# A change to a kernel

A Trainium2 kernel in raw Bass. Each change is traced through the code before it is run; then its result is given, and at the end why.

## The inputs

From the reference program:

~~~python
D_MODEL = 1024
BATCH = 1
SEQ = 512
DEPTH = 1
SSD_EXPAND = 2
SSD_D_INNER = SSD_EXPAND * D_MODEL
SSD_HEAD_DIM = 64
SSD_HEADS = SSD_D_INNER // SSD_HEAD_DIM
SSD_GROUPS = 4
SSD_HEADS_PER_GROUP = SSD_HEADS // SSD_GROUPS
SSD_STATE = 128
SSD_CONV = 4
SSD_CHUNK = 128
SSD_BC = SSD_GROUPS * SSD_STATE
SSD_XBC = SSD_D_INNER + 2 * SSD_BC
SSD_IN = SSD_D_INNER + SSD_XBC + SSD_HEADS
SGU_WIDTH = D_MODEL
SGU_GROUPS = 8
SGU_GROUP_DIM = SGU_WIDTH // SGU_GROUPS
SGU_CHUNK = 128
SGU_IN = 2 * SGU_WIDTH
N_BRANCH = 2
GATE_IN = N_BRANCH * D_MODEL
IN_COLS = SSD_IN + SGU_IN + GATE_IN
MIX_WIDTH = SSD_D_INNER + SGU_WIDTH
D_FF = 2816
FFN_CONV = 3
NORM_EPS = 1e-6
LN_EPS = 1e-5
kernel_name = "hybrid_ssd_sgu_convffn_block"
~~~

The reference program's inputs, by name, type and shape:

~~~text
x: float32 [1, 512, 1024]
norm1_w: float32 [1, 1024]
w_in: float32 [1, 1024, 9248]
b_gate: float32 [1, 2048]
conv_a_w: float32 [1, 4, 3072]
conv_a_b: float32 [1, 3072]
dt_bias: float32 [1, 32]
a_log: float32 [1, 32]
d_skip: float32 [1, 32]
ssd_norm_w: float32 [1, 2048]
uv_b: float32 [1, 2048]
v_ln_w: float32 [1, 1024]
v_ln_b: float32 [1, 1024]
w_spatial: float32 [1, 8, 128, 128]
b_spatial: float32 [1, 8, 128]
w_branch: float32 [1, 3072, 1024]
w_out: float32 [1, 1024, 1024]
norm2_w: float32 [1, 1024]
w_up: float32 [1, 1024, 5632]
conv_f_w: float32 [1, 3, 5632]
conv_f_b: float32 [1, 5632]
w_down: float32 [1, 2816, 1024]
final_norm_w: float32 [1024]
~~~

## The kernel

This version passes the check below. Parts that the changes do not touch are left out, as marked.

~~~python
from contextlib import ExitStack, contextmanager
import concourse.bass as bass
from concourse import mybir
F32 = mybir.dt.float32
F32R = mybir.dt.float32r
BF16 = mybir.dt.bfloat16
ALU = mybir.AluOpType
ACT = mybir.ActivationFunctionType
P = 128
W = 512
D = 1024
S = 512
NT = S // P
KD = D // P
DI = 2048
NH = 32
HD = 64
NG = 4
HG = NH // NG
SG = 8
FF = 2816
KF = FF // P
FC = KF // 2
NORM_EPS, LN_EPS = 1e-6, 1e-5
# ... lines 25 to 27 left out
Q_B, Q_C, Q_X0, Q_Z, Q_V, Q_U, Q_GB, Q_PB, Q_GA, Q_PA, Q_WO, Q_UP = 0, 1, 2, 3, 10, 12, 14, 16, 18, 20, 24, 26
Q_DOWN = Q_UP + FC
UNITS = 4 * Q_DOWN + KF
J_PAR, J_N1, J_DT, J_CUM, J_TOT, J_PART = 0, 1, 9, 10, 11, 12
J_SSD, SSD_JOBS = 16, 24
# ... lines 33 to 40 left out
A_HEAD = (2, 3, 4, 5, 6, 7, 8, 9)
A_XS = (10, 11, 12, 13)
A_YD, A_OFF, A_ST = (14, 16, 19, 22), (None, 17, 20, 23), (15, 18, 21, None)
C_CAW, C_CAB, C_N1, C_N2, C_SN, C_BS, C_CFB, C_CF2, C_CF0 = 0, 96, 120, 128, 136, 152, 160, 204, 256
class Steps:
    def __init__(self, eng, sem):
        self.eng, self.sem, self.base, self.k = eng, sem, 0, 0
    def mark(self, ins):
        ins.then_inc(self.sem, 1)
        self.k += 1
        return self.base + self.k
    def wait(self, value):
        self.eng.wait_ge(self.sem, value)
    def link(self, ins):
        self.wait(self.mark(ins))
    @contextmanager
    def loop(self, n, per):
        base = self.base + self.k
        with self.eng.Fori(0, n) as i:
            self.base, self.k = base + i * per, 0
            yield i
            assert self.k == per, f"steps of the body: {self.k}, not {per}"
        self.base, self.k = base + n * per, 0
def hybrid_block(nc, x, norm1_w, w_in, b_gate, conv_a_w, conv_a_b, dt_bias, a_log, d_skip,
                 ssd_norm_w, uv_b, v_ln_w, v_ln_b, w_spatial, b_spatial, w_branch, w_out,
                 norm2_w, w_up, conv_f_w, conv_f_b, w_down, final_norm_w, out):
    ds = bass.ds
# ... lines 68 to 74 left out
    with ExitStack() as ctx:
        def sb(name, shape, dt=F32, where=ctx):
            return where.enter_context(nc.sbuf_tensor(name, shape, dt))
        def sem(name):
            return ctx.enter_context(nc.semaphore(name))
        raw = sb("raw", [P, 2, 2, W])
        whi = sb("whi", [P, 4, 2, W], F32R)
        wlo = sb("wlo", [P, 4, 2, W], F32R)
        t1h = sb("t1h", [P, KD, S], F32R)
        t1l = sb("t1l", [P, KD, S], F32R)
        ident = sb("ident", [P, P])
        tri = sb("tri", [P, P])
        par = sb("par", [P, 344])
        convx = sb("convx", [P, 2, W + 4])
        rst = sb("rst", [P, 4 * NT])
# ... lines 90 to 99 stand in the diff
        prow = sb("prow", [P, 3, P], where=s0)
        s0.close()
        s1 = ExitStack()
        yy = sb("yy", [P, NT, DI], where=s1)
        s2 = ExitStack()
        bf = sb("bf", [P, NG, S], where=s2)
        cf = sb("cf", [P, NG, S], where=s2)
# ... lines 107 to 111 left out
        dif = sb("dif", [P, 2, NT, P], where=s2)
# ... lines 113 to 119 left out
        conv1 = sb("conv1", [P, 2, W], where=s2)
# ... lines 121 to 123 left out
        acum = sb("acum", [P, NT, NH], where=s2)
# ... lines 125 to 152 left out
        mg = sb("mg", [P, NT, D], where=s3)
# ... lines 154 to 168 left out
        conv2 = sb("conv2", [P, 4, W])
# ... lines 170 to 175 left out
        acc = ctx.enter_context(nc.psum_tensor("acc", [P, NT, W], F32))
        aux = ctx.enter_context(nc.psum_tensor("aux", [P, 4, W], F32))
# ... lines 178 to 182 left out
        acc_free = sem("acc_free")
        aux_ready = sem("aux_ready")
        aux_free = sem("aux_free")
# ... lines 186 to 188 left out
        prow_in = sem("prow_in")
# ... lines 190 to 196 left out
        squares = sem("squares")
        msq_ready = sem("msq_ready")
        rst_ready = sem("rst_ready")
        normed = sem("normed")
# ... lines 201 to 212 left out
        silu_ready = sem("silu_ready")
        cur_ready = sem("cur_ready")
        exp_ready = sem("exp_ready")
# ... lines 216 to 221 left out
        y_ready = sem("y_ready")
# ... lines 223 to 229 left out
        flo = sem("flo")
        fsilu = sem("fsilu")
        fconv = sem("fconv")
        fprod = sem("fprod")
# ... lines 234 to 239 left out
        T_X, T_UP = 8, 8 + 4 * NG
        block = ctx.enter_context(nc.Block())
        @block.sync
        def _(sp):
            def unit(q, p, halves):
                if not (isinstance(q, int) and 4 * q + p < 2):
                    sp.wait_ge(lo_ready, 4 * q + p - 1)
                for dst, src in halves:
                    sp.dma_start(dst, src).then_inc(loaded[p % 2], 16)
            def chunk(q, view, k0, col):
                for p in range(4):
# ... lines 251 to 256 stand in the diff
            with sp.Fori(0, NG - 1) as j:
                chunk(Q_Z + 2 * j, win_v, 0, Z0 + j * W)
                chunk(Q_Z + 1 + 2 * j, win_v, 0, X0 + W + j * W)
            chunk(Q_Z + 2 * (NG - 1), win_v, 0, Z0 + (NG - 1) * W)
            row = lambda a: a.rearrange("l n -> (l n)").partition_broadcast(P)
            sp.wait_ge(cur_ready, 2 * NG)
            sp.dma_start(uvb[:, :], row(uv_b)).then_inc(rows_in, 16)
            sp.dma_start(lnw[:, :], row(v_ln_w)).then_inc(rows_in, 16)
            sp.dma_start(lnb[:, :], row(v_ln_b)).then_inc(rows_in, 16)
# ... lines 266 to 293 left out
        def _(pool):
            st = Steps(pool, pool_steps)
            def lo(q, p):
                n = 4 * q + p
                pool.wait_ge(hi_ready, n + 1)
                nc.gpsimd.tensor_tensor(wlo[:, p, :, :], raw[:, p % 2, :, :], whi[:, p, :, :].bitcast(F32),
                                        ALU.subtract).then_inc(lo_ready, 1)
            n_root = [0]
            def root(i, lo=0, hi=NT):
                n_root[0] += 1
                pool.wait_ge(msq_ready, n_root[0])
                cut = slice(i * NT + lo, i * NT + hi)
                nc.gpsimd.tensor_tensor(rst[:, cut], msq[:, cut], minus_half[:, lo:hi], ALU.pow).then_inc(rst_ready, 1)
            for t, v in ((ident, 0.0), (tri, 1.0), (ones, 1.0), (convx, 0.0)):
                nc.gpsimd.memset(t[:], v).then_inc(consts, 1)
            nc.gpsimd.memset(minus_half[:, :], -0.5).then_inc(y_ready, 1)
            pool.wait_ge(y_ready, 1)
            pool.wait_ge(consts, 4)
            nc.gpsimd.affine_select(out=ident[:, :], in_=ident[:, :], compare_op=ALU.not_equal, fill=1.0,
# ... lines 313 to 319 stand in the diff
            for i in range(3):
                nc.gpsimd.affine_select(out=sel[:, :, :], in_=sel[:, :, :], compare_op=ALU.not_equal,
# ... lines 322 to 328 stand in the diff
                qz = Q_Z + 2 * j
                lo(qz + 1, 0)
                lo(qz + 1, 1)
                lo(qz + 1, 2)
                lo(qz + 1, 3)
                for c in range(NT):
                    g8 = ds(j * HG, HG)
                    if c < 3:
                        pool.wait_ge(xdt_ready, 4 * j + c + 1)
                        pool.wait_ge(aux_ready, J_SSD + SSD_JOBS * j + (A_ST[c - 1] + 1 if c else 0))
# ... lines 339 to 342 left out
                    if c in (1, 2):
# ... lines 344 to 346 left out
                        nc.gpsimd.tensor_tensor(sv, sv, etot[:, c, g8].unsqueeze(2).to_broadcast([P, HG, HD]),
                                                ALU.mult).then_inc(state_dec, 1)
                    if c:
                        pool.wait_ge(yt_ready, 3 * j + c)
                    else:
                        pool.wait_ge(aux_free, J_SSD + SSD_JOBS * j + A_YD[0] + 1)
                    pool.wait_ge(acc_free, 4 * qz + c + 1)
                    nc.gpsimd.tensor_tensor(yy[:, c, ds(j * W, W)], yt[:, :], zs[:, c, :],
                                            ALU.mult).then_inc(y_ready, 1)
                    lo(qz + 2, c)
            with pool.Fori(0, NG - 1) as j:
                group(j)
# ... lines 359 to 365 stand in the diff
                if t == 0:
                    pool.wait_ge(rows_in, 48)
# ... lines 368 to 373 stand in the diff
            root(3)
            with pool.Fori(0, FC - 1) as i:
                for p in range(4):
                    lo(Q_UP + 1 + i, p)
            for n in range(KF):
                lo(Q_DOWN + n // 4, n % 4)
            for t in range(NT):
                root(0, t, t + 1)
        @block.scalar
        def _(act):
            st = Steps(act, act_steps)
# ... lines 385 to 401 left out
            def conv_in(a, f, tile):
                act.wait_ge(acc_ready, 4 * a + f + 1)
                if not (isinstance(tile, int) and tile < 2):
                    act.wait_ge(conv_ready, tile - 1)
                nc.scalar.activation(convx[:, f % 2, 3:3 + W], acc[:, f, :], ACT.Copy).then_inc(acc_free, 1)
            def conv_silu(f, tile, dst):
                act.wait_ge(conv_ready, tile + 1)
                nc.scalar.activation(dst, conv1[:, f % 2, :], ACT.Silu).then_inc(silu_ready, 1)
            def conv_chunk(a, tile, dst, between):
                hi(a + 1, 0)
                hi(a + 1, 1)
                hi(a + 1, 2)
# ... lines 414 to 438 stand in the diff
                nc.scalar.activation(xn[:, t, :], xr[:, t, :], ACT.Square,
                                     accum_out=ssq[:, t:t + 1]).then_inc(squares, 1)
            act.dma_start(wdt[:, :, :], win_v[:, :, DT0:DT0 + NH]).then_inc(wdt_in, 16)
            act.dma_start(small[:, 0, :], dt_bias.rearrange("l n -> (l n)").partition_broadcast(P)).then_inc(small_in, 16)
# ... lines 443 to 450 stand in the diff
                if k in (3, 5, 7):
                    hi(Q_B, (k - 1) // 2)
            act.wait_ge(wdt_in, 16)
            nc.scalar.activation(wdth[:, :, :], wdt[:, :, :], ACT.Copy).then_inc(wdt_hi, 1)
            nothing = lambda where: None
            def decay_tables(where):
                if where == 0:
                    act.wait_ge(consts, 11)
                    act.wait_ge(aux_free, J_CUM + 1)
                    nc.scalar.activation(eac[:, :, :], acum[:, :, :], ACT.Exp).then_inc(cum_exp, 1)
                    act.wait_ge(cum_ready, 1)
                    nc.scalar.activation(etot[:, :, :], etot[:, :, :], ACT.Exp).then_inc(cum_exp, 1)
                    nc.scalar.activation(dsd[:, :, :], dsd[:, :, :], ACT.Exp).then_inc(cum_exp, 1)
# ... lines 464 to 469 stand in the diff
            conv_chunk(Q_B, 0, lambda f: bf[:, f, :], nothing)
            act.wait_ge(dt_pre, 1)
            nc.scalar.activation(dex[:, :, :], du[:, :, :], ACT.Exp).then_inc(dt_exp, 1)
            act.wait_ge(small_in, 48)
            st.link(nc.scalar.activation(small[:, 1, :], small[:, 1, :], ACT.Exp))
            act.wait_ge(dt_one, 1)
# ... lines 476 to 501 stand in the diff
                    if t == 0:
# ... lines 503 to 514 stand in the diff
                        current(j + 1, 0)
# ... lines 516 to 529 stand in the diff
                nc.scalar.activation(cut, cut, func).then_inc(done, 1)
            def activated(q, i, dst, func, done):
                for p in range(3):
                    hi(q + 1, p)
                for t in range(NT):
                    activate(q, t, i, dst, func, done)
                    if t == 2:
                        hi(q + 1, 3)
            GELU = ACT.Gelu_apprx_tanh
# ... lines 539 to 544 stand in the diff
            split_yb = lambda *ks: [aux_split(J_YB + k, t2h[:, k, :]) for k in ks]
            hi(Q_GB + 2, 0)
            hi(Q_GB + 2, 1)
            split_yb(0, 1)
# ... lines 549 to 595 left out
            for t in range(NT):
                act.wait_ge(acc_free, 4 * (Q_WO + 1) + t + 1)
                nc.scalar.activation(hn[:, t, :], hh[:, t, :], ACT.Square,
                                     accum_out=ssq[:, NT + t:NT + t + 1]).then_inc(squares, 1)
            def ffn(i, first=False):
# ... lines 601 to 612 left out
                for f in range(2):
                    act.wait_ge(fprod, 2 * i + f + 1)
                    nc.scalar.activation(fth[:, ds(2 * i + f, 1), :], conv2[:, 2 + f, :].unsqueeze(1),
                                         ACT.Copy).then_inc(fhi, 1)
            ffn(0, first=True)
            act.preload_act_table(ACT.Silu)
            with act.Fori(0, FC - 1) as i:
                ffn(i + 1)
            for n in range(4, KF):
# ... lines 622 to 628 stand in the diff
        def _(dve):
            st = Steps(dve, dve_steps)
            V = nc.vector
            tok = lambda ap: ap.unsqueeze(1).to_broadcast([P, NT, NH])
            v4 = lambda ap: ap.rearrange("p (t n) -> p t n", t=4)
            vh = lambda ap: ap.rearrange("p (h d) -> p h d", h=HG)
            heads = lambda ap: ap.unsqueeze(2).to_broadcast([P, HG, HD])
            flat = lambda ap: ap.rearrange("p t n -> p (t n)")
            causal = tri[:, :].unsqueeze(1).to_broadcast([P, 4, P])
            n_root = [0]
            def rsqrt(i, src, n, eps, wait=True):
                V.tensor_scalar(msq[:, i * NT:(i + 1) * NT], src, 1.0 / n, eps, ALU.mult,
                                ALU.add).then_inc(msq_ready, 1)
# ... lines 642 to 683 stand in the diff
            V.tensor_tensor(dpre[:, :, :], bank3(J_DT), tok(small[:, 0, :]), ALU.add).then_inc(aux_free, 1)
            dve.wait_ge(aux_free, J_DT + 1)
            V.scalar_tensor_tensor(du[:, :, :], dpre[:, :, :], -1.0, dpre[:, :, :], ALU.mult,
                                   ALU.min).then_inc(dt_pre, 1)
            dve.wait_ge(dt_exp, 1)
            V.tensor_scalar(du[:, :, :], dex[:, :, :], 1.0, None, ALU.add).then_inc(dt_one, 1)
            dve.wait_ge(dt_one, 1)
            st.link(V.scalar_tensor_tensor(dex[:, :, :], du[:, :, :], 1.0, dex[:, :, :], ALU.subtract, ALU.subtract))
            st.link(V.reciprocal(adt[:, :, :], du[:, :, :]))
# ... lines 693 to 702 left out
            src = acum[:, :, :].rearrange("p t (g h) -> p (t g) h", g=NG)
            for i in range(2):
                st.link(V.tensor_copy(parb[:, :, :], src))
                st.link(V.tensor_copy(part[:, :, i, :], parb[:, :, :]))
                ins = V.tensor_tensor(part[:, :, 2, :], src, part[:, :, i, :], ALU.subtract)
                if i == 0:
                    st.link(ins)
                    src = part[:, :, 2, :]
            ins.then_inc(part_ready, 1)
            dve.wait_ge(aux_ready, J_TOT + 1)
# ... lines 713 to 722 stand in the diff
                bank = lambda k: aux[:, (J_SSD + k) % 4, :]
                g8 = ds(HG * j, HG)
                def exponent(h):
# ... lines 726 to 734 stand in the diff
                def tokens(c):
                    dve.wait_ge(aux_ready, base + A_XS[c] + 1)
                    V.tensor_tensor(vh(xdt[:, c, :]), vh(bank(A_XS[c])), heads(dt[:, c, g8]),
                                    ALU.mult).then_inc(xdt_ready, 1)
                    V.tensor_tensor(vh(dx[:, c, :]), vh(bank(A_XS[c])), heads(small[:, 2, g8]),
                                    ALU.mult).then_inc(aux_free, 1)
                dve.wait_ge(aux_ready, base + A_BT + 1)
                V.tensor_copy(bt[:, :, :], v4(bank(A_BT))).then_inc(aux_free, 1)
                dve.wait_ge(aux_ready, base + A_CB + 1)
                V.tensor_tensor(cbm[:, :, :], v4(bank(A_CB)), causal, ALU.mult).then_inc(aux_free, 1)
# ... lines 745 to 754 left out
            def ssd_chunk(j, c):
                base = J_SSD + SSD_JOBS * j
                bank = lambda k: aux[:, (J_SSD + k) % 4, :]
# ... lines 758 to 761 left out
                if c:
# ... lines 763 to 766 left out
                    dve.wait_ge(aux_free, base + A_OFF[c] + 1)
                    V.tensor_tensor(yt[:, :], yt[:, :], dx[:, c, :], ALU.add).then_inc(yt_ready, 1)
                if c < NT - 1:
                    dve.wait_ge(aux_ready, base + A_ST[c] + 1)
                    if c:
                        dve.wait_ge(state_dec, 2 * j + c)
                        V.tensor_tensor(state[:, :], bank(A_ST[c]), state[:, :], ALU.add).then_inc(aux_free, 1)
                    else:
                        V.tensor_copy(state[:, :], bank(A_ST[c])).then_inc(aux_free, 1)
            with st.loop(NG - 1, 12) as j:
# ... lines 777 to 785 stand in the diff
            def biased(a, i, dst, bias, col):
                for t in range(NT):
                    dve.wait_ge(acc_ready, 4 * a + t + 1)
                    V.tensor_tensor(dst[:, t, ds(i * W, W)], acc[:, t, :], bias[:, ds(col + i * W, W)],
                                    ALU.add).then_inc(acc_free, 1)
            dve.wait_ge(rows_in, 48)
# ... lines 792 to 800 stand in the diff
                                ALU.mult).then_inc(aux_free, 1)
            for t in range(NT):
                dve.wait_ge(uv_act, NT + t + 1)
                for i in range(2):
                    last = st.mark(V.bn_stats(bns[:, t, i, :], vv[:, t, i * W:(i + 1) * W]))
                st.wait(last)
                st.link(V.bn_aggr(bna[:, t, :], bns[:, t, :, :].rearrange("p a b -> p (a b)")))
            rsqrt(2, bna[:, :, 1], 1, LN_EPS)
            for t in range(NT):
# ... lines 810 to 815 stand in the diff
            for g in range(SG):
                dve.wait_ge(aux_ready, J_MIX + g + 1)
                ug = uu[:, :, g * P:(g + 1) * P]
                V.scalar_tensor_tensor(ug, v4(aux[:, (J_MIX + g) % 4, :]), par[:, C_BS + g:C_BS + g + 1], ug,
                                       ALU.add, ALU.mult).then_inc(aux_free, 1)
            dve.wait_ge(gate_rows_in, 16)
            biased(Q_GB, 0, mg, bgt, D)
# ... lines 823 to 869 left out
            def residual(a, c, *tiles):
                for t in tiles or range(NT):
                    dve.wait_ge(acc_ready, 4 * a + t + 1)
                    cut = slice(c * W, (c + 1) * W)
                    V.tensor_tensor(hh[:, t, cut], acc[:, t, :], hh[:, t, cut], ALU.add).then_inc(acc_free, 1)
            dve.wait_ge(xr_again, 16)
            residual(Q_WO, 0)
            on_channels = lambda k: transposed(J_N2 + k, t1l[:, k, :], t1h[:, k, :], par[:, C_N2 + k:C_N2 + k + 1])
            for k in range(4):
                on_channels(k)
# ... lines 880 to 886 stand in the diff
                ins = V.tensor_scalar(diag[:, t * P:(t + 1) * P], ident[:, :], rst[:, 3 * NT + t:3 * NT + t + 1], None,
                                      ALU.mult)
            ins.then_inc(diag_ready, 1)
            dve.wait_ge(aux_ready, J_RB + 1)
            V.tensor_copy(rbc[:, :], aux[:, J_RB % 4, :]).then_inc(aux_free, 1)
            dve.wait_ge(aux_free, J_RB + 1)
            def ffn(i):
                a, tile = Q_UP + i, T_UP + 4 * i
                def scaled(f):
                    if f >= 2:
                        dve.wait_ge(conv_ready, tile + f - 1)
                    dve.wait_ge(acc_ready, 4 * a + f + 1)
# ... lines 899 to 923 stand in the diff
                    V.tensor_tensor(ftl[:, ds(2 * i + f, 1), :], conv2[:, 2 + f, :].unsqueeze(1),
                                    fth[:, ds(2 * i + f, 1), :].bitcast(F32), ALU.subtract).then_inc(flo, 1)
            ffn(0)
            with st.loop(FC - 1, 8) as i:
                ffn(i + 1)
            residual(Q_DOWN, 0)
            dve.wait_ge(fnw_in, 16)
# ... lines 931 to 940 stand in the diff
            MM = nc.tensor.matmul
            def unit(n, slot, first, last, a, acts, ks, kind, at=None):
                pe.wait_ge(lo_ready, n + 1)
                ah, al = acts
                for t in range(4):
                    if first and not (isinstance(a, int) and a == 0):
                        pe.wait_ge(acc_free, 4 * a + t - 3)
                    for r, k in enumerate(ks):
                        for i, (w, x) in enumerate(((whi, ah), (whi, al), (wlo, ah))):
                            flags = dict(start=first and r == 0 and i == 0, stop=last and r == 1 and i == 2)
                            if kind == "tokens":
                                ins = MM(acc[:, t, :], x[:, k, t * P:(t + 1) * P], w[:, slot, r, :], **flags)
                            elif kind == "channels":
                                ins = MM(acc[:, t, :], w[:, slot, r, t * P:(t + 1) * P], x[:, k, :], **flags)
                            else:
                                ins = MM(acc[:, t, :], w[:, slot, t // 2, r * 256 + t % 2 * P:r * 256 + t % 2 * P + P],
# ... lines 957 to 967 left out
            def job(n, k=None):
                if not (isinstance(n, int) and n < 4):
                    pe.wait_ge(aux_free, n - 3)
                return aux[:, (n if k is None else k) % 4, :]
            def turn(n, src, last_inc=aux_ready):
                bank = job(n)
                for t in range(NT):
                    ins = nc.tensor.transpose(bank[:, t * P:(t + 1) * P], src(t), ident[:, :])
                ins.then_inc(aux_ready, 1)
            t1, t2 = (t1h, t1l), (t2h, t2l)
            pe.wait_ge(consts, 6)
            pe.wait_ge(prow_in, 9 * 16)
# ... lines 980 to 987 stand in the diff
                    pe.wait_ge(wdt_lo, 1)
                    bank = job(J_DT)
                    for t in range(NT):
                        for k in range(KD):
                            for i, (x, w) in enumerate(((t1h, wdth), (t1l, wdth), (t1h, wdtl))):
                                ins = MM(bank[:, t * NH:(t + 1) * NH], x[:, k, t * P:(t + 1) * P], w[:, k, :],
                                         start=k == 0 and i == 0, stop=k == KD - 1 and i == 2)
                    ins.then_inc(aux_ready, 1)
            gemm(Q_B, Q_B, t1, "channels", raw_dt, parts=J_N1)
# ... lines 997 to 1002 left out
            def parts_over(p):
                if p == 0:
                    pe.wait_ge(part_ready, 1)
                    for g in range(NG):
                        bank = job(J_PART + g)
                        for t in range(NT):
                            ins = nc.tensor.transpose(bank[0:3 * HG, t * P:(t + 1) * P],
# ... lines 1010 to 1015 left out
            def decays(j):
                base = J_SSD + SSD_JOBS * j
                bank = lambda k: job(base + k, J_SSD + k)
# ... lines 1019 to 1021 left out
                def tokens(c):
                    b = bank(A_XS[c])
                    for f in range(4):
                        ins = nc.tensor.transpose(b[:, f * P:(f + 1) * P], xf[:, f, c * P:(c + 1) * P], ident[:, :])
                    ins.then_inc(aux_ready, 1)
                def between(p):
                    if p == 0:
                        pe.wait_ge(cur_ready, 2 * j + 2)
                        b = bank(A_BT)
                        for c in range(NT):
                            ins = nc.tensor.transpose(b[:, c * P:(c + 1) * P], bcur[:, c * P:(c + 1) * P], ident[:, :])
                        ins.then_inc(aux_ready, 1)
                        b = bank(A_CB)
                        for c in range(NT):
                            cc = slice(c * P, (c + 1) * P)
                            ins = MM(b[:, cc], bcur[:, cc], ccur[:, cc], start=True, stop=True)
                        ins.then_inc(aux_ready, 1)
                        head(0)
                        head(1)
                    elif p == 1:
                        for h in (2, 3, 4, 5):
                            head(h)
# ... lines 1044 to 1055 stand in the diff
                bank = lambda k: job(base + k, J_SSD + k)
                def between(c):
                    if c == 0:
                        pe.wait_ge(m_ready, HG * j + HG)
                        pe.wait_ge(xdt_ready, NT * j + NT)
                    b = bank(A_YD[c])
                    for h in range(HG):
                        cut = slice(h * HD, (h + 1) * HD)
                        ins = MM(b[:, cut], mm[:, h, c, :], xdt[:, c, cut], start=True, stop=True)
                    ins.then_inc(aux_ready, 1)
# ... lines 1066 to 1077 left out
            last = chunks(NG - 1)
# ... lines 1079 to 1145 left out
            for t in range(4):
                for n in range(KF - 4, KF):
                    if t == 0:
                        pe.wait_ge(lo_ready, 4 * Q_DOWN + n + 1)
                    for r in range(2):
                        k = 2 * (n - half) + r
                        for i, (w, x) in enumerate(((whi, fth), (whi, ftl), (wlo, fth))):
                            ins = MM(acc[:, t, :], x[:, k, t * P:(t + 1) * P], w[:, n % 4, r, :], start=False,
# ... lines 1154 to 1172 left out
~~~

## The check

Each version is built for the chip and then run in the instruction-level simulator with its race detector on. The run must end, and the outputs must be finite and agree with the reference within bounds. A version can fail by a data race, a semaphore race, a deadlock, NaN or inf, wrong values, a read of memory that it has not written, or a refusal by the build. The simulator fills memory that was never written with NaN and refuses most reads of bytes that still belong to an earlier tile.

## Change 1, to the kernel above

~~~diff
--- before.py
+++ after.py
@@ -90,10 +90,8 @@
         msq = sb("msq", [P, 4 * NT])
         minus_half = sb("minus_half", [P, NT])
         ssq = sb("ssq", [P, 3 * NT])
-        ssy = sb("ssy", [P, NT, NG])
         bns = sb("bns", [P, NT, 2, 6])
         bna = sb("bna", [P, NT, 2])
-        junk = sb("junk", [P, W], BF16)
         s0 = ExitStack()
         xr = sb("xr", [P, NT, D], where=s0)
         xn = sb("xn", [P, NT, D], where=s0)
@@ -251,6 +249,16 @@
                     unit(q, p, [(raw[:, p % 2, r, :], view[:, k0 + 2 * p + r, ds(col, W)]) for r in range(2)])
             for t in range(NT):
                 sp.dma_start(xr[:, t, :], x_v[:, t, :]).then_inc(x_in[t], 16)
+            sp.dma_start(prow[0:96, 0, :], conv_a_w.rearrange("l k (t p) -> (l k t) p", p=P)).then_inc(prow_in, 16)
+            sp.dma_start(prow[96:120, 0, :], conv_a_b.rearrange("l (t p) -> (l t) p", p=P)).then_inc(prow_in, 16)
+            sp.dma_start(prow[120:128, 0, :], norm1_w.rearrange("l (t p) -> (l t) p", p=P)).then_inc(prow_in, 16)
+            sp.dma_start(prow[0:8, 1, :], norm2_w.rearrange("l (t p) -> (l t) p", p=P)).then_inc(prow_in, 16)
+            sp.dma_start(prow[8:24, 1, :], ssd_norm_w.rearrange("l (t p) -> (l t) p", p=P)).then_inc(prow_in, 16)
+            sp.dma_start(prow[24:32, 1, :], b_spatial.rearrange("l g p -> (l g) p")).then_inc(prow_in, 16)
+            sp.dma_start(prow[32:76, 1, :], conv_f_b.rearrange("l (t p) -> (l t) p", p=P)).then_inc(prow_in, 16)
+            cfw = conv_f_w.rearrange("l k (t p) -> (l k t) p", p=P)
+            sp.dma_start(prow[76:120, 1, :], cfw[88:132, :]).then_inc(prow_in, 16)
+            sp.dma_start(prow[0:88, 2, :], cfw[0:88, :]).then_inc(prow_in, 16)
             chunk(Q_B, win_v, 0, B0)
             chunk(Q_C, win_v, 0, C0)
             chunk(Q_X0, win_v, 0, X0)
@@ -313,7 +321,10 @@
                                     base=0, pattern=[[-1, P]], channel_multiplier=1).then_inc(consts, 1)
             nc.gpsimd.affine_select(out=tri[:, :], in_=tri[:, :], compare_op=ALU.is_ge, fill=0.0,
                                     base=0, pattern=[[1, P]], channel_multiplier=-1).then_inc(consts, 1)
-            root(0)
+            for t in range(NT):
+                root(0, t, t + 1)
+            for p in range(4):
+                lo(Q_B, p)
             for t in (sel, acb):
                 nc.gpsimd.memset(t[:], 0.0).then_inc(consts, 1)
             pool.wait_ge(consts, 8)
@@ -322,7 +333,7 @@
                                         fill=1.0, base=-HG * i, pattern=[[-1, HG], [0, P]],
                                         channel_multiplier=1).then_inc(consts, 1)
                 pool.wait_ge(consts, 9 + i)
-            for q in range(Q_Z + 1):
+            for q in range(Q_C, Q_Z + 1):
                 for p in range(4):
                     lo(q, p)
             def group(j):
@@ -359,7 +370,6 @@
             group(NG - 1)
             for p in range(4):
                 lo(Q_U, p)
-            root(1)
             root(2)
             for t in range(NT):
                 pool.wait_ge(ln_ready, t + 1)
@@ -368,6 +378,7 @@
                 st.link(nc.gpsimd.tensor_tensor(vv[:, t, :], vv[:, t, :], lnw[:, :], ALU.mult))
                 nc.gpsimd.tensor_tensor(vv[:, t, :], vv[:, t, :], lnb[:, :], ALU.add).then_inc(v_ready, 1)
                 lo(Q_U + 1, t)
+            root(1)
             with pool.Fori(0, Q_UP + 1 - Q_GB) as i:
                 for p in range(4):
                     lo(Q_GB + i, p)
@@ -414,25 +425,15 @@
                 between(0)
                 conv_in(a, 0, tile)
                 conv_in(a, 1, tile + 1)
-                conv_silu(0, tile, dst(0))
                 between(1)
                 conv_in(a, 2, tile + 2)
+                conv_silu(0, tile, dst(0))
+                conv_in(a, 3, tile + 3)
                 conv_silu(1, tile + 1, dst(1))
-                conv_in(a, 3, tile + 3)
                 hi(a + 1, 3)
                 between(2)
                 conv_silu(2, tile + 2, dst(2))
                 conv_silu(3, tile + 3, dst(3))
-            act.dma_start(prow[0:96, 0, :], conv_a_w.rearrange("l k (t p) -> (l k t) p", p=P)).then_inc(prow_in, 16)
-            act.dma_start(prow[96:120, 0, :], conv_a_b.rearrange("l (t p) -> (l t) p", p=P)).then_inc(prow_in, 16)
-            act.dma_start(prow[120:128, 0, :], norm1_w.rearrange("l (t p) -> (l t) p", p=P)).then_inc(prow_in, 16)
-            act.dma_start(prow[0:8, 1, :], norm2_w.rearrange("l (t p) -> (l t) p", p=P)).then_inc(prow_in, 16)
-            act.dma_start(prow[8:24, 1, :], ssd_norm_w.rearrange("l (t p) -> (l t) p", p=P)).then_inc(prow_in, 16)
-            act.dma_start(prow[24:32, 1, :], b_spatial.rearrange("l g p -> (l g) p")).then_inc(prow_in, 16)
-            act.dma_start(prow[32:76, 1, :], conv_f_b.rearrange("l (t p) -> (l t) p", p=P)).then_inc(prow_in, 16)
-            cfw = conv_f_w.rearrange("l k (t p) -> (l k t) p", p=P)
-            act.dma_start(prow[76:120, 1, :], cfw[88:132, :]).then_inc(prow_in, 16)
-            act.dma_start(prow[0:88, 2, :], cfw[0:88, :]).then_inc(prow_in, 16)
             act.preload_act_table(ACT.Copy)
             for t in range(NT):
                 act.wait_ge(x_in[t], 16)
@@ -443,8 +444,6 @@
             act.dma_start(small[:, 1, :], a_log.rearrange("l n -> (l n)").partition_broadcast(P)).then_inc(small_in, 16)
             act.dma_start(small[:, 2, :], d_skip.rearrange("l n -> (l n)").partition_broadcast(P)).then_inc(small_in, 16)
             hi(Q_B, 0)
-            act.wait_ge(rst_ready, 1)
-            nc.scalar.activation(xn[:, NT - 1, :], xr[:, NT - 1, :], ACT.Copy, scale=rst[:, NT - 1:NT]).then_inc(normed, 1)
             act.wait_ge(aux_free, J_PAR + 1)
             for k in range(KD):
                 aux_split(J_N1 + k, t1h[:, k, :], par[:, C_N1 + k:C_N1 + k + 1])
@@ -464,6 +463,10 @@
                     for g in range(NG):
                         act.wait_ge(aux_ready, J_PART + g + 1)
                         nc.scalar.activation(acb[0:3 * HG, g, :], aux[0:3 * HG, (J_PART + g) % 4, :], ACT.Copy).then_inc(aux_free, 1)
+                elif where == 1:
+                    act.wait_ge(silu_ready, 8)
+                    current(0, 0)
+                    current(0, 1)
             def current(g, which):
                 src, dst = ((bf, bcur), (cf, ccur))[which]
                 nc.scalar.activation(dst[:, :].unsqueeze(1), src[:, ds(g, 1), :], ACT.Copy).then_inc(cur_ready, 1)
@@ -476,26 +479,19 @@
             nc.scalar.activation(dln[:, :, :], du[:, :, :], ACT.Ln).then_inc(dt_ln, 1)
             conv_chunk(Q_C, 4, lambda f: cf[:, f, :], nothing)
             conv_chunk(Q_X0, T_X, lambda f: xf[:, f, :], decay_tables)
-            act.wait_ge(silu_ready, 8)
-            current(0, 0)
-            current(0, 1)
             def decay(j, *hs):
                 for h in hs:
                     act.wait_ge(aux_free, J_SSD + SSD_JOBS * j + A_HEAD[h] + 1)
-                    last = st.mark(nc.scalar.activation(dif[:, h % 2, :, :], dif[:, h % 2, :, :], ACT.Relu, scale=-1.0))
-                st.wait(last)
-                for h in hs:
-                    nc.scalar.activation(dif[:, h % 2, :, :], dif[:, h % 2, :, :], ACT.Exp,
-                                         scale=-1.0).then_inc(exp_ready, 1)
+                    nc.scalar.activation(dif[:, h % 2, :, :], dif[:, h % 2, :, :], ACT.Exp).then_inc(exp_ready, 1)
             def beside_z(j):
                 a = Q_Z + 2 * j
                 hi(a + 1, 0)
+                act.preload_act_table(ACT.Exp)
                 decay(j, 0, 1)
                 hi(a + 1, 1)
                 decay(j, 2, 3)
-                decay(j, 4, 5)
                 hi(a + 1, 2)
-                decay(j, 6, 7)
+                decay(j, 4, 5, 6, 7)
                 act.preload_act_table(ACT.Silu)
                 for t in range(NT):
                     act.wait_ge(acc_ready, 4 * a + t + 1)
@@ -503,12 +499,7 @@
                         act.wait_ge(y_ready, 4 * j + 1)
                     nc.scalar.activation(zs[:, t, :], acc[:, t, :], ACT.Silu).then_inc(acc_free, 1)
                 hi(a + 1, 3)
-            def y_square(j, c):
-                act.wait_ge(y_ready, NT * j + c + 2)
-                act.wait_ge(squares, NT + NT * j + c)
-                nc.scalar.activation(junk[:, :], yy[:, c, ds(j * W, W)], ACT.Square,
-                                     accum_out=ssy[:, c, ds(j, 1)]).then_inc(squares, 1)
-            with st.loop(NG - 1, HG) as j:
+            with act.Fori(0, NG - 1) as j:
                 beside_z(j)
                 def between(where):
                     if where == 1:
@@ -516,14 +507,10 @@
                     elif where == 2:
                         act.wait_ge(aux_ready, J_SSD + SSD_JOBS * j + SSD_JOBS)
                         current(j + 1, 1)
-                    y_square(j, where)
                 conv_chunk(Q_Z + 1 + 2 * j, T_X + 4 + 4 * j, lambda f: xf[:, f, :], between)
-                y_square(j, 3)
             beside_z(NG - 1)
             for p in range(4):
                 hi(Q_V + 1, p)
-            for c in range(NT):
-                y_square(NG - 1, c)
             def activate(a, t, i, dst, func, done):
                 act.wait_ge(acc_free, 4 * a + t + 1)
                 cut = dst[:, t, ds(i * W, W)]
@@ -539,6 +526,12 @@
             for t in range(NT):
                 activate(Q_V, t, 0, vv, GELU, uv_act)
             activated(Q_V + 1, 1, vv, GELU, uv_act)
+            for t in range(NT):
+                act.wait_ge(y_ready, NT * NG + 1)
+                nc.scalar.activation(mg[:, 2 * (t % 2):2 * (t % 2) + 2, :].rearrange("p a n -> p (a n)"), yy[:, t, :],
+                                     ACT.Square, accum_out=ssq[:, NT + t:NT + t + 1]).then_inc(squares, 1)
+                if t == 1:
+                    act.wait_ge(squares, NT + 2)
             with act.Fori(0, 2) as i:
                 activated(Q_U + i, i, uu, GELU, uv_act)
             activated(Q_GB, 0, mg, ACT.Sigmoid, g_act)
@@ -622,7 +615,7 @@
                 hi(Q_DOWN + n // 4, n % 4)
             for t in range(NT):
                 act.wait_ge(acc_free, 4 * (Q_DOWN + 1) + t + 1)
-                act.wait_ge(squares, 2 * NT + NT * NG + t)
+                act.wait_ge(squares, 3 * NT + t)
                 nc.scalar.activation(conv2[:, 0:2, :].rearrange("p a n -> p (a n)"), hh[:, t, :], ACT.Square,
                                      accum_out=ssq[:, 2 * NT + t:2 * NT + t + 1]).then_inc(squares, 1)
         @block.vector
@@ -642,42 +635,62 @@
                 n_root[0] += 1
                 if wait:
                     dve.wait_ge(rst_ready, n_root[0])
+            def rsqrt_tile(t, i):
+                V.tensor_scalar(msq[:, t:t + 1], ssq[:, i:i + 1], 1.0 / D, NORM_EPS, ALU.mult,
+                                ALU.add).then_inc(msq_ready, 1)
+                n_root[0] += 1
             n_hi = [0]
             def transposed(job, dst_l, dst_h, scale=1.0):
                 n_hi[0] += 1
                 dve.wait_ge(aux_hi, n_hi[0])
                 V.scalar_tensor_tensor(dst_l, aux[:, job % 4, :], scale, dst_h.bitcast(F32), ALU.mult,
                                        ALU.subtract).then_inc(aux_free, 1)
-            dve.wait_ge(squares, NT)
-            rsqrt(0, ssq[:, 0:NT], D, NORM_EPS)
-            for t in range(NT - 1):
+            for t in range(NT):
+                dve.wait_ge(squares, t + 1)
+                rsqrt_tile(t, t)
+                if t == NT - 1:
+                    dve.wait_ge(aux_ready, J_PAR + 1)
+                    last = st.mark(V.tensor_copy(par[:, 0:248], aux[:, 0, 0:248]))
+                    V.tensor_copy(par[:, 256:344], aux[:, 0, 256:344]).then_inc(aux_free, 1)
+                dve.wait_ge(rst_ready, t + 1)
                 V.tensor_scalar(xn[:, t, :], xr[:, t, :], rst[:, t:t + 1], None, ALU.mult).then_inc(normed, 1)
-            dve.wait_ge(aux_ready, J_PAR + 1)
-            st.link(V.tensor_copy(par[:, 0:248], aux[:, 0, 0:248]))
-            V.tensor_copy(par[:, 256:344], aux[:, 0, 256:344]).then_inc(aux_free, 1)
+            st.wait(last)
             dve.wait_ge(aux_free, J_PAR + 1)
             for k in range(KD):
                 transposed(J_N1 + k, t1l[:, k, :], t1h[:, k, :], par[:, C_N1 + k:C_N1 + k + 1])
             dve.wait_ge(wdt_hi, 1)
             V.tensor_tensor(wdtl[:, :, :], wdt[:, :, :], wdth[:, :, :].bitcast(F32), ALU.subtract).then_inc(wdt_lo, 1)
-            def conv(f, taps, wcols, bcol, dst):
-                off = 4 - taps
-                src = convx[:, f % 2, :]
-                st.link(V.tensor_scalar(dst, src[:, off:off + W], par[:, wcols[0]], par[:, bcol], ALU.mult, ALU.add))
-                for i in range(1, taps):
-                    ins = V.scalar_tensor_tensor(dst, src[:, off + i:off + i + W], par[:, wcols[i]], dst,
-                                                 ALU.mult, ALU.add)
-                    if i < taps - 1:
-                        st.link(ins)
+            class Conv:
+                def __init__(self, f, taps, wcols, bcol, dst, ready):
+                    self.f, self.taps, self.wcols, self.bcol, self.dst, self.ready = f, taps, wcols, bcol, dst, ready
+                    self.i = 0
+                def step(self):
+                    i, off = self.i, 4 - self.taps + self.i
+                    src = convx[:, self.f % 2, off:off + W]
+                    if i == 0:
+                        self.ready()
+                        ins = V.tensor_scalar(self.dst, src, par[:, self.wcols[0]], par[:, self.bcol], ALU.mult, ALU.add)
                     else:
+                        st.wait(self.last)
+                        ins = V.scalar_tensor_tensor(self.dst, src, par[:, self.wcols[i]], self.dst, ALU.mult, ALU.add)
+                    if i == self.taps - 1:
                         ins.then_inc(conv_ready, 1)
+                    else:
+                        self.last = st.mark(ins)
+                    self.i += 1
             def conv_a(a, f, tile, col):
-                dve.wait_ge(acc_free, 4 * a + f + 1)
-                if not (isinstance(tile, int) and tile < 2):
-                    dve.wait_ge(silu_ready, tile - 1)
-                conv(f, 4, [ds(C_CAW + 24 * i + col, 1) for i in range(4)], ds(C_CAB + col, 1), conv1[:, f % 2, :])
-            for f in range(4):
-                conv_a(Q_B, f, f, 16 + f)
+                def ready():
+                    dve.wait_ge(acc_free, 4 * a + f + 1)
+                    if not (isinstance(tile, int) and tile < 2):
+                        dve.wait_ge(silu_ready, tile - 1)
+                return Conv(f, 4, [ds(C_CAW + 24 * i + col, 1) for i in range(4)], ds(C_CAB + col, 1),
+                            conv1[:, f % 2, :], ready)
+            def conv_pair(a, f, tile, col):
+                two = [conv_a(a, f + i, tile + i, col + i) for i in range(2)]
+                for i in (0, 0, 1, 0, 1, 0, 1, 1):
+                    two[i].step()
+            conv_pair(Q_B, 0, 0, 16)
+            conv_pair(Q_B, 2, 2, 18)
             bank3 = lambda job: aux[:, job % 4, 0:P].rearrange("p (t h) -> p t h", t=NT)
             dve.wait_ge(aux_ready, J_DT + 1)
             dve.wait_ge(small_in, 48)
@@ -713,10 +726,10 @@
             V.tensor_copy(etot[:, :, :], bank3(J_TOT)).then_inc(aux_free, 1)
             dve.wait_ge(aux_free, J_TOT + 1)
             V.tensor_tensor(dsd[:, :, :], etot[:, :, :], acum[:, :, :], ALU.subtract).then_inc(cum_ready, 1)
-            for f in range(4):
-                conv_a(Q_C, f, 4 + f, 20 + f)
-            for f in range(4):
-                conv_a(Q_X0, f, T_X + f, f)
+            for f in (0, 2):
+                conv_pair(Q_C, f, 4 + f, 20 + f)
+            for f in (0, 2):
+                conv_pair(Q_X0, f, T_X + f, f)
             dve.wait_ge(cum_exp, 3)
             def beside_z(j):
                 base = J_SSD + SSD_JOBS * j
@@ -726,9 +739,10 @@
                     dve.wait_ge(aux_ready, base + A_HEAD[h] + 1)
                     if h >= 2:
                         dve.wait_ge(m_ready, HG * j + h - 1)
-                    V.tensor_tensor(dif[:, h % 2, :, :], v4(bank(A_HEAD[h])),
-                                    acum[:, :, ds(HG * j + h, 1)].to_broadcast([P, NT, P]),
-                                    ALU.subtract).then_inc(aux_free, 1)
+                    for c in range(NT):
+                        ins = V.tensor_scalar(dif[:, h % 2, c, :], bank(A_HEAD[h])[:, c * P:(c + 1) * P],
+                                              acum[:, c, ds(HG * j + h, 1)], 0.0, ALU.subtract, ALU.min)
+                    ins.then_inc(aux_free, 1)
                 def masked(h):
                     dve.wait_ge(exp_ready, HG * j + h + 1)
                     V.tensor_tensor(mm[:, h, :, :], dif[:, h % 2, :, :], cbm[:, :, :], ALU.mult).then_inc(m_ready, 1)
@@ -777,9 +791,9 @@
                 beside_z(j)
                 for c in range(3):
                     ssd_chunk(j, c)
-                for f in range(4):
-                    conv_a(Q_Z + 1 + 2 * j, f, T_X + 4 + 4 * j + f, 4 * j + 4 + f)
+                conv_pair(Q_Z + 1 + 2 * j, 0, T_X + 4 + 4 * j, 4 * j + 4)
                 ssd_chunk(j, 3)
+                conv_pair(Q_Z + 1 + 2 * j, 2, T_X + 4 + 4 * j + 2, 4 * j + 6)
             beside_z(NG - 1)
             for c in range(NT):
                 ssd_chunk(NG - 1, c)
@@ -792,9 +806,6 @@
             dve.wait_ge(y_ready, NT * NG + 1)
             with dve.Fori(0, 2) as i:
                 biased(Q_V + i, i, vv, uvb, D)
-            dve.wait_ge(squares, NT + NT * NG)
-            st.link(V.reduce_sum(ssq[:, NT:2 * NT], ssy[:, :, :], mybir.AxisListType.X))
-            rsqrt(1, ssq[:, NT:2 * NT], DI, NORM_EPS, wait=False)
             for i in range(2):
                 dve.wait_ge(aux_ready, J_WT + i + 1)
                 V.tensor_tensor(wst[:, 4 * i:4 * i + 4, :], v4(aux[:, (J_WT + i) % 4, :]), causal,
@@ -810,6 +821,8 @@
                 r = rst[:, 2 * NT + t:2 * NT + t + 1]
                 V.tensor_scalar(vv[:, t, :], vv[:, t, :], bna[:, t, 0:1], r, ALU.subtract,
                                 ALU.mult).then_inc(ln_ready, 1)
+            dve.wait_ge(squares, 2 * NT)
+            rsqrt(1, ssq[:, NT:2 * NT], DI, NORM_EPS, wait=False)
             with dve.Fori(0, 2) as i:
                 biased(Q_U + i, i, uu, uvb, 0)
             dve.wait_ge(uv_act, 4 * NT)
@@ -880,7 +893,7 @@
             residual(Q_WO + 1, 1)
             for k in range(4, KD):
                 on_channels(k)
-            dve.wait_ge(squares, 2 * NT + NT * NG)
+            dve.wait_ge(squares, 3 * NT)
             st.link(V.memset(ones2[:, :], 1.0))
             rsqrt(3, ssq[:, NT:2 * NT], D, NORM_EPS)
             for t in range(NT):
@@ -899,25 +912,35 @@
                     V.tensor_tensor(convx[:, f % 2, 3:3 + W], acc[:, f, :], rbc[:, :], ALU.mult).then_inc(acc_free, 1)
                 def conv_f(f):
                     col = 2 * i + f if f < 2 else KF + 2 * i + f - 2
-                    dve.wait_ge(acc_free, 4 * a + f + 1)
-                    if not isinstance(i, int):
-                        dve.wait_ge(flo if f >= 2 else fprod, 2 * i)
-                    conv(f, 3, [ds(C_CF0 + col, 1), ds(C_CF0 + 2 * KF + col, 1), ds(C_CF2 + col, 1)],
-                         ds(C_CFB + col, 1), conv2[:, f, :])
+                    def ready():
+                        dve.wait_ge(acc_free, 4 * a + f + 1)
+                        if not isinstance(i, int):
+                            dve.wait_ge(flo if f >= 2 else fprod, 2 * i)
+                    return Conv(f, 3, [ds(C_CF0 + col, 1), ds(C_CF0 + 2 * KF + col, 1), ds(C_CF2 + col, 1)],
+                                ds(C_CFB + col, 1), conv2[:, f, :], ready)
                 def product(f):
                     dve.wait_ge(conv_ready, tile + 2 + f + 1)
                     dve.wait_ge(fsilu, 2 * i + f + 1)
                     V.tensor_tensor(conv2[:, 2 + f, :], conv2[:, f, :], conv2[:, 2 + f, :],
                                     ALU.mult).then_inc(fprod, 1)
+                g0, g1, v0, v1 = (conv_f(f) for f in range(4))
                 scaled(0)
+                g0.step()
                 scaled(1)
-                conv_f(0)
+                g0.step()
+                g1.step()
+                g0.step()
+                g1.step()
                 scaled(2)
-                conv_f(1)
+                g1.step()
+                v0.step()
                 scaled(3)
-                conv_f(2)
+                v0.step()
+                v1.step()
+                v0.step()
+                v1.step()
                 product(0)
-                conv_f(3)
+                v1.step()
                 product(1)
                 for f in range(2):
                     dve.wait_ge(fhi, 2 * i + f + 1)
@@ -931,10 +954,9 @@
             for t in range(NT):
                 residual(Q_DOWN + 1, 1, t)
                 r = rst[:, t:t + 1]
-                dve.wait_ge(squares, 2 * NT + NT * NG + t + 1)
-                V.tensor_scalar(msq[:, t:t + 1], ssq[:, 2 * NT + t:2 * NT + t + 1], 1.0 / D, NORM_EPS, ALU.mult,
-                                ALU.add).then_inc(msq_ready, 1)
-                dve.wait_ge(rst_ready, n_root[0] + t + 1)
+                dve.wait_ge(squares, 3 * NT + t + 1)
+                rsqrt_tile(t, 2 * NT + t)
+                dve.wait_ge(rst_ready, n_root[0])
                 V.scalar_tensor_tensor(hh[:, t, :], hh[:, t, :], r, fnw[:, :], ALU.mult, ALU.mult).then_inc(final, 1)
         @block.tensor
         def _(pe):
@@ -980,8 +1002,14 @@
             for i, n in enumerate((P, 120, 88)):
                 ins = nc.tensor.transpose(aux[:, 0, i * P:i * P + n], prow[0:n, i, :], ident[0:n, 0:n])
             ins.then_inc(aux_ready, 1)
-            pe.wait_ge(normed, NT)
-            for k in range(KD):
+            banks = [job(J_N1 + k) for k in range(3)]
+            for t in range(NT):
+                pe.wait_ge(normed, t + 1)
+                for k, bank in enumerate(banks):
+                    ins = nc.tensor.transpose(bank[:, t * P:(t + 1) * P], xn[:, t, k * P:(k + 1) * P], ident[:, :])
+                    if t == NT - 1:
+                        ins.then_inc(aux_ready, 1)
+            for k in range(3, KD):
                 turn(J_N1 + k, lambda t: xn[:, t, k * P:(k + 1) * P])
             def raw_dt(p):
                 if p == 3:
@@ -1044,12 +1072,10 @@
                     elif p == 2:
                         head(6)
                         head(7)
+                    else:
                         pe.wait_ge(silu_ready, T_X + 4 * j + 4)
-                        tokens(0)
-                        tokens(1)
-                    else:
-                        tokens(2)
-                        tokens(3)
+                        for c in range(NT):
+                            tokens(c)
                 return between
             def chunks(j):
                 base = J_SSD + SSD_JOBS * j
~~~

### Trace

1. Hunks in order.
- Allocation: `ssy` and `junk` are removed.
- SP: nine `prow` loads arrive after the x loads (`prow_in`).
- Pool start: four one-column `root(0, t, t + 1)`, then `lo(Q_B, p)` ahead of the `sel`/`acb` memsets. Later `root(1)` moves behind `lo(Q_U + 1, t)`.
- ACT conv_chunk: `conv_in` 2 and 3 move ahead of `conv_silu` 0 and 1. The ACT `prow` loads and the `normed` copy go.
- ACT: `current(0, *)` moves inside Q_X0. `decay` becomes one Exp. `y_square` is replaced by four Squares into `mg`, and the final `squares` constants change.
- DVE: per-tile rsqrt, convs stepped in pairs, exponent by four `tensor_scalar`, `ssd_chunk(j, 3)` between pairs, `rsqrt(1)` after `rsqrt(2)`, ffn convs interleaved.
- PE: the first three N1 transposes go tile by tile over banks 1 to 3. All `tokens` move to p == 3.

2. `prow`: nine DMAs of 16 give 144, and PE waits `prow_in, 9 * 16`. Rows are 0-96-120-128, then 0-8-24-32-76-120, then 0-88. The transposes use n = 128, 120, 88, so every row read is loaded. The full count is the only value waited for, so completion order across DMA engines is harmless.

3. Start, tile by tile. ACT's Square t writes `xn[:, t]` and raises `squares`. DVE waits `squares, t + 1`, writes `msq[:, t]`, and raises `msq_ready` to t+1. Pool root number t+1 reads that column, and DVE waits `rst_ready, t + 1` before overwriting `xn[:, t]`. At t = 3 DVE first waits `aux_ready, 1`, which PE gives after `prow` alone, before any `normed` wait. No cycle. `par` is covered by `st.wait(last)` and `aux_free` 1.

4. PE: `banks` are jobs 1, 2, 3, integers below 4, so no wait is needed and bank 0 is not among them. `aux_ready` rises to 2, 3, 4 only at t = 3, in bank order. Job 4 reuses bank 0 and `job(4)` waits `aux_free, 1`, the `par` copy. While ACT reads bank 1, PE may write 2 or 3, which is a different bank. These transposes add nothing to a partial sum, so interleaving banks costs no bits.

5. Could `lo(Q_B, 3)` before the `sel` memsets lock up? It needs `hi(Q_B, 3)` at k = 7, which needs PE turns that need `consts` 6. That count is reached earlier. ACT's `consts, 11` wait comes only in Q_X0. The early lines pass.

6. Root numbering. DVE produces 1-4 tiles, 5 = `rsqrt(2)`, 6 = `rsqrt(1)`, 7 = `rsqrt(3)`, 8-11 final. Pool consumes four of root 0, root(2), root(1), root(3), then four. Same order. `rsqrt(1)` has `wait=False`, and formerly the wait of `rsqrt(2)` covered it. Does anything cover it now? Its consumer is in left-out lines. Pool issues root(1) before every `lo(Q_GB...)`, and PE's Q_GB units wait `lo_ready`, whose increment by a later Pool instruction is this kernel's order for earlier ones. DVE then waits `acc_ready` in `biased(Q_GB, ...)`, so any DVE use after that is behind root(1).

7. Pool now stops at root(1) behind `lo(Q_U + 1, 3)`. That lo needs ACT's `hi(Q_U + 1, 3)`, after `activate` t = 2, after DVE's `biased(Q_U)`, which follows a non-waiting `rsqrt(1)`. `rsqrt(1)` needs `squares` 8, issued by ACT before its Q_U loop and needing only `y_ready` 17. The chain has no loop.

8. `squares`: 4 at start, 5-8 for yy, 9-12 for hn, 13-16 final. DVE waits 8, 12, then 13 on; ACT's last loop waits 12+t. In the `mg` scratch, t = 0 uses rows 0:2, t = 1 uses 2:4, then a wait for 6 before rows are reused. `[P, 2048]` matches `yy[:, t, :]`. DVE writes `mg` in `biased(Q_GB)` only after `squares` 8. 1 to 16 agree everywhere printed.

9. `mg` lies in `s3`, over `s2` bytes, and is now written earlier. The last group's `yt`, `zs`, `xdt`, `mm`, `state` and `ccur` uses all precede the final Pool product, which makes `y_ready` 17. ACT waits that itself. Whether another buffer sits under `mg` (the spatial weights' source, say) is in left-out lines.

10. Removing `y_square` removes ACT waits on `y_ready`. Who protects `zs`? `act.wait_ge(y_ready, 4 * j + 1)` at t == 0 remains, covering all four products of the group before.

11. Decay. Old: exp(-relu(-d)); new: exp(min(d, 0)), equal. The `tensor_scalar` has one PSUM tensor, a `[P, 1]` SBUF pointer and an immediate, all legal. Only the fourth raises `aux_free`; DVE is a strict FIFO, and `diag` relies on the same last increment. For h = 6, DVE waits `m_ready` 8j+5 (masked 4), needing `exp_ready` 8j+5, which ACT gives before waiting for head 6. `hi(a + 1, 2)` now precedes decay 4: PE unit (a, 2) follows heads 2-5, and head 5 needs only head 1's bank freed. It closes without Exp 4.

12. ACT's `st` steps vanish with `act.Fori`; no mark remains in that body.

13. Conv pair, order 0,0,1,0,1,0,1,1: tile 0 finishes before tile 1, so `conv_ready` counts in tile order. `conv_in` 2 waits tile+1 (conv 0 done with convx[0]) and `conv_in` 3 waits tile+2. Conv 2 waits `silu_ready` tile+1, which ACT issues after `conv_in` 2; conv 3 waits tile+2, issued after `conv_in` 3, itself needing only conv 1. Marks per loop trip: 4 x 3 = 12, as `st.loop(NG - 1, 12)` demands.

14. `ssd_chunk(j, 3)` ahead of pair 2: job 22 needs job 18 freed (chunk 1), 23 needs 19 (chunk 2). The Pool product of c = 2 needs no `hi(a + 1, 3)`. ACT's where == 2 wait for job 23 depends on PE and those chunks, not on conv 2 or 3.

15. FFN: g0 ends before `scaled(2)`, g1 before `scaled(3)`, v0 at its third step before `product(0)`, v1 before `product(1)`. Completion order is g0, g1, v0, v1. Marks are 4 x 2 = 8. Each `ready` runs after its `scaled`.

16. `current(0, *)` in where == 1 waits `silu_ready, 8`, from Q_B and Q_C silus already issued. `tokens` at p == 3 keep job order 10-13, and unit 3 needs lo(a, 3) from the group before.

17. No fault is found. The riskiest access is the early Square into `mg`, closed by `act.wait_ge(y_ready, NT * NG + 1)` and DVE's `dve.wait_ge(squares, 2 * NT)`. Next is the `rsqrt(1)` result without its own wait, covered through `lo_ready`. What remains is a possible race in unseen lines. The forecast is a pass.

Verdict before the run: it passes the check (chance of passing: 80 in 100).

### Result

The version passed the check.

## Why change 1 passed

A near version deadlocked:

~~~text
DeadlockException: Deadlock detected!
simulate(): machine quiescent with 17 timeline(s) still parked — deadlock:
  core 0 I-1127: parked on SemWait { wait: SyncWait { sync_type: semaphore, id: 102, ant_name: Some("hi_ready"), wait_mode: sem_ge_imm, wait_value: Some(53), wait_reg: None }, receive_overhead_ns: 35 }
  core 0 I-1693: parked on SemWait { wait: SyncWait { sync_type: semaphore, id: 123, ant_name: Some("squares"), wait_mode: sem_ge_imm, wait_value: Some(8), wait_reg: None }, receive_overhead_ns: 4 }
[cut]
~~~

From that version to this one:

~~~diff
--- before.py
+++ after.py
@@ -532,5 +532,5 @@
                                      ACT.Square, accum_out=ssq[:, NT + t:NT + t + 1]).then_inc(squares, 1)
                 if t == 1:
-                    act.wait_ge(squares, 2 * NT)
+                    act.wait_ge(squares, NT + 2)
             with act.Fori(0, 2) as i:
                 activated(Q_U + i, i, uu, GELU, uv_act)
~~~

The place nearest to breaking is ACT's own wait in the new Square loop over `yy`. ACT is the only engine that increments `squares`. After the four start Squares the count is 4, and t = 0 and t = 1 bring it to 6. At t = 1 `act.wait_ge(squares, NT + 2)` asks for exactly 6. ACT therefore goes on to t = 2 and 3, which raise the count to 8. The wait also orders the reuse of `mg` rows 0:2 and 2:4 as scratch.

The near version asked for `2 * NT`, which is 8, while Squares 7 and 8 stood behind that wait on ACT's own in-order queue. The message shows a wait on `squares` for 8. It names no engine: it may be ACT's, or DVE's `dve.wait_ge(squares, 2 * NT)`, and likely both parked. The other line, `hi_ready` 53, fits Pool's `lo(Q_U + 1, 0)`, since 4 * 13 + 0 + 1 = 53. Its `hi` is issued in `activated(Q_U + i, ...)`, behind ACT's blocked loop.

The deciding rule comes from the code's counts, with the PSUM page's strict FIFO for ScalarE: a wait cannot be met by increments queued behind it.

The trace in hindsight. The forecast was right. Step 8 decided it: it counts yy Squares as 5-8 and places "a wait for 6" before the `mg` rows are reused, though it does not spell out that exactly 6 are issued by then.

Step 7 is false where it says `squares` 8 is "needing only `y_ready` 17": it also needs ACT's self-wait for 6, the line the near version got wrong. Step 3 is false in "after `prow` alone": PE also waits `consts, 6`, which Pool supplies before its roots, so the conclusion stands.

Step 6 rested on a left-out consumer of `rsqrt(1)`, and step 9 on left-out buffers under `mg`. The pass settles both doubts for the simulator only; a chip was not run.

To carry over. When a loop gains a wait on a semaphore that only its own in-order engine raises, count the increments issued before that wait and check that its value does not exceed them, while still covering the buffer reuse.
